# Synchronisation at the head of the TensorE weight-chunk loop in a fused two-block kernel (split-precision weight stream)

A Trainium2 kernel in raw Bass, reviewed for correctness before it was run.

## The reference

~~~python
import math
import jax, jax.numpy as jnp
from jax import lax
import numpy as np
D_MODEL = 2048
BATCH = 1
SEQ = 256
DEPTH = 1
N_BRANCHES = 3
POOL_WINDOWS = (2, 4, 8, 16)
N_POOL_GROUPS = 4
POOL_DIM = D_MODEL // 2
POOL_GROUP_DIM = POOL_DIM // N_POOL_GROUPS
CONV_DIM = D_MODEL // 2
CONV_WIDTH = 3
N_HEADS = 8
HEAD_DIM = 128
N_KV_HEADS = 2
GROUP = N_HEADS // N_KV_HEADS
ATTN_DIM = N_HEADS * HEAD_DIM
IDX_HEADS = 16
IDX_DIM = 64
TOPK_MAX = 256
Q_BLOCK = 128
NUM_BUCKETS = 32
MAX_EXACT = NUM_BUCKETS // 2
MAX_DISTANCE = 128
BRANCH_DIM = D_MODEL // 2
MLP_HIDDEN = 4 * D_MODEL
NORM_EPS = 1e-6
IN_SPLITS = (POOL_DIM, CONV_DIM, CONV_DIM, CONV_DIM, ATTN_DIM, N_KV_HEADS * HEAD_DIM,
             N_KV_HEADS * HEAD_DIM, IDX_HEADS * IDX_DIM, IDX_DIM, IDX_HEADS)
IN_WIDTH = sum(IN_SPLITS)
def _split_points():
    pts, acc = [], 0
    for w in IN_SPLITS[:-1]:
        acc += w
        pts.append(acc)
    return pts
def rmsnorm(x, g):
    xf = x.astype(jnp.float32)
    y = xf * lax.rsqrt(jnp.mean(jnp.square(xf), axis=-1, keepdims=True) + NORM_EPS)
    return (y * g.astype(jnp.float32)).astype(x.dtype)
def t5_bucket(dist):
    n = jnp.maximum(dist, 0)
    nf = jnp.maximum(n, 1).astype(jnp.float32)
    large = MAX_EXACT + (jnp.log(nf / MAX_EXACT) / math.log(MAX_DISTANCE / MAX_EXACT)
                         * (NUM_BUCKETS - MAX_EXACT)).astype(jnp.int32)
    large = jnp.minimum(large, NUM_BUCKETS - 1)
    return jnp.where(n < MAX_EXACT, n, large)
def pool_mixer(u, pool_w, pool_scale):
    B, S, _ = u.shape
    ug = u.astype(jnp.float32).reshape(B, S, N_POOL_GROUPS, POOL_GROUP_DIM)
    c0 = jnp.concatenate([jnp.zeros((B, 1, N_POOL_GROUPS, POOL_GROUP_DIM), jnp.float32),
                          jnp.cumsum(ug, axis=1)], axis=1)
    t = jnp.arange(S)
    win = jnp.array(POOL_WINDOWS, jnp.int32)
    lo = jnp.maximum(t[:, None] + 1 - win[None, :], 0)
    g_ar = jnp.arange(N_POOL_GROUPS)[None, :]
    window_sum = c0[:, 1:] - c0[:, lo, g_ar]
    cnt = (t[:, None] + 1 - lo).astype(jnp.float32)[None, :, :, None]
    d = window_sum / cnt - ug
    y = jnp.einsum('bsgc,gcd->bsgd', d, pool_w.astype(jnp.float32))
    return (y.reshape(B, S, POOL_DIM) * pool_scale.astype(jnp.float32)).astype(u.dtype)
def conv_mixer(u, gate_c, gate_b, conv_w):
    z = gate_c * u
    y = lax.conv_general_dilated(z, conv_w[:, None, :], window_strides=(1,),
                                 padding=[(CONV_WIDTH - 1, 0)],
                                 dimension_numbers=('NWC', 'WIO', 'NWC'),
                                 feature_group_count=CONV_DIM)
    return gate_b * y
def sparse_attention(q, k, v, q_idx, k_idx, w_idx, rel_bias):
    B, S = q.shape[0], q.shape[1]
    topk = min(TOPK_MAX, S // 4)
    nblk = S // Q_BLOCK
    key_pos = jnp.arange(S)
    k_idx32 = k_idx.astype(jnp.float32)
    table = rel_bias.astype(jnp.float32)
    def to_blocks(a):
        return jnp.moveaxis(a.reshape((B, nblk, Q_BLOCK) + a.shape[2:]), 1, 0)
    def block_fn(args):
        qb, qib, wb, blk = args
        q_pos = blk * Q_BLOCK + jnp.arange(Q_BLOCK)
        dots = jnp.einsum('bthd,bsd->bths', qib.astype(jnp.float32), k_idx32)
        score = jnp.einsum('bth,bths->bts', wb.astype(jnp.float32) * IDX_HEADS ** -0.5,
                           jax.nn.relu(dots))
        causal = key_pos[None, :] <= q_pos[:, None]
        score = jnp.where(causal[None], score, -jnp.inf)
        _, idx = lax.top_k(score, topk)
        k_sel = jax.vmap(lambda kb, ib: kb[ib])(k, idx)
        v_sel = jax.vmap(lambda vb, ib: vb[ib])(v, idx)
        qg = qb.reshape(B, Q_BLOCK, N_KV_HEADS, GROUP, HEAD_DIM).astype(jnp.float32)
        logits = jnp.einsum('btgrd,btkgd->btgrk', qg, k_sel.astype(jnp.float32)) * HEAD_DIM ** -0.5
        dist = q_pos[None, :, None] - idx
        bias = table[t5_bucket(dist)]
        bias = bias.reshape(B, Q_BLOCK, topk, N_KV_HEADS, GROUP).transpose(0, 1, 3, 4, 2)
        logits = jnp.where((dist >= 0)[:, :, None, None, :], logits + bias, -jnp.inf)
        p = jax.nn.softmax(logits, axis=-1)
        o = jnp.einsum('btgrk,btkgd->btgrd', p, v_sel.astype(jnp.float32))
        return o.reshape(B, Q_BLOCK, ATTN_DIM).astype(q.dtype)
    out = lax.map(block_fn, (to_blocks(q), to_blocks(q_idx), to_blocks(w_idx),
                             jnp.arange(nblk, dtype=jnp.int32)))
    return jnp.moveaxis(out, 0, 1).reshape(B, S, ATTN_DIM)
def first_inputs(seed: int = 0) -> dict:
    key = jax.random.key(seed)
    ks = jax.random.split(key, 13)
    def nrm(k, shape, scale):
        return jax.random.normal(k, shape, jnp.float32) * scale
    return {
        'x': nrm(ks[0], (BATCH, SEQ, D_MODEL), 1.0),
        'norm_gains': 1.0 + nrm(ks[1], (DEPTH, 4, D_MODEL), 0.05),
        'w_in': nrm(ks[2], (DEPTH, D_MODEL, IN_WIDTH), D_MODEL ** -0.5),
        'pool_w': nrm(ks[3], (DEPTH, N_POOL_GROUPS, POOL_GROUP_DIM, POOL_GROUP_DIM), POOL_GROUP_DIM ** -0.5),
        'pool_scale': 1.0 + nrm(ks[4], (DEPTH, POOL_DIM), 0.05),
        'conv_w': nrm(ks[5], (DEPTH, CONV_WIDTH, CONV_DIM), CONV_WIDTH ** -0.5),
        'rel_bias': nrm(ks[6], (NUM_BUCKETS, N_HEADS), 0.5),
        'w_branch': nrm(ks[7], (DEPTH, N_BRANCHES, BRANCH_DIM, D_MODEL), BRANCH_DIM ** -0.5),
        'w_gate': nrm(ks[8], (DEPTH, D_MODEL, N_BRANCHES * D_MODEL), D_MODEL ** -0.5),
        'b_gate': nrm(ks[9], (DEPTH, N_BRANCHES, D_MODEL), 0.1),
        'w_out': nrm(ks[10], (DEPTH, D_MODEL, D_MODEL), D_MODEL ** -0.5),
        'w_up': nrm(ks[11], (DEPTH, D_MODEL, MLP_HIDDEN), D_MODEL ** -0.5),
        'w_down': nrm(ks[12], (DEPTH, MLP_HIDDEN, D_MODEL), MLP_HIDDEN ** -0.5),
    }
def first_block(x, norm_gains, w_in, pool_w, pool_scale, conv_w, rel_bias, w_branch,
              w_gate, b_gate, w_out, w_up, w_down):
    B, S, D = x.shape
    pts = _split_points()
    for l in range(DEPTH):
        g = norm_gains[l]
        h = rmsnorm(x, g[0])
        proj = h @ w_in[l]
        (u_pool, u_conv, c_gate, b_gate_conv, q, k, v, qi, ki, wi) = jnp.split(proj, pts, axis=-1)
        y_pool = pool_mixer(u_pool, pool_w[l], pool_scale[l])
        y_conv = conv_mixer(u_conv, c_gate, b_gate_conv, conv_w[l])
        y_attn = sparse_attention(q.reshape(B, S, N_HEADS, HEAD_DIM),
                                  k.reshape(B, S, N_KV_HEADS, HEAD_DIM),
                                  v.reshape(B, S, N_KV_HEADS, HEAD_DIM),
                                  qi.reshape(B, S, IDX_HEADS, IDX_DIM), ki, wi, rel_bias)
        branches = jnp.stack([y_pool, y_conv, y_attn], axis=2)
        up = jnp.einsum('bsnc,ncd->bsnd', branches, w_branch[l])
        gates = jax.nn.sigmoid((h @ w_gate[l]).reshape(B, S, N_BRANCHES, D) + b_gate[l])
        mixed = jnp.sum(gates * up, axis=2) @ w_out[l]
        x = x + rmsnorm(mixed, g[1])
        h = rmsnorm(x, g[2])
        m = jnp.square(jax.nn.relu(h @ w_up[l])) @ w_down[l]
        x = x + rmsnorm(m, g[3])
    return x
CTX_LEN = 256
GRID_W = 64
ATT_W = (3 * D_MODEL) // 4
N_Q_HEADS = ATT_W // HEAD_DIM
N_KV_HEADS_2 = 4
Q_PER_KV = N_Q_HEADS // N_KV_HEADS_2
KV_W = N_KV_HEADS_2 * HEAD_DIM
FNET_W = D_MODEL // 4
N_FNET_GROUPS = 4
FNET_GROUP = FNET_W // N_FNET_GROUPS
ROPE_THETA = 10000.0
ROPE_AXIS_DIM = HEAD_DIM // 2
ROPE_NFREQ = ROPE_AXIS_DIM // 2
EPS = 1e-6
OFF_Q = 0
OFF_K = OFF_Q + ATT_W
OFF_V = OFF_K + KV_W
OFF_ZA = OFF_V + KV_W
OFF_UB = OFF_ZA + ATT_W
OFF_ZB = OFF_UB + FNET_W
OFF_GA = OFF_ZB + FNET_W
OFF_GB = OFF_GA + D_MODEL
IN_W = OFF_GB + D_MODEL
R_ZA = 0
R_UB = OFF_UB - OFF_ZA
R_ZB = OFF_ZB - OFF_ZA
R_GA = OFF_GA - OFF_ZA
R_GB = OFF_GB - OFF_ZA
def _rmsnorm(x, g):
    xf = x.astype(jnp.float32)
    y = xf * lax.rsqrt(jnp.mean(xf * xf, axis=-1, keepdims=True) + EPS)
    return (y * g.astype(jnp.float32)).astype(x.dtype)
def _modulate(h, shift, scale):
    return h * (1 + scale) + shift
def _heads(p, lo, n_heads):
    b, n, _ = p.shape
    return p[..., lo:lo + n_heads * HEAD_DIM].reshape(b, n, n_heads, HEAD_DIM)
def _axial_rope_tables(n_tokens):
    rows = n_tokens // GRID_W
    row_pos = jnp.repeat(jnp.arange(rows, dtype=jnp.float32), GRID_W)
    col_pos = jnp.tile(jnp.arange(GRID_W, dtype=jnp.float32), rows)
    inv = ROPE_THETA ** (-jnp.arange(ROPE_NFREQ, dtype=jnp.float32) / ROPE_NFREQ)
    ang = jnp.stack([row_pos[:, None] * inv, col_pos[:, None] * inv], axis=1)
    return jnp.cos(ang), jnp.sin(ang)
def _rope(x, cos, sin):
    b, n, h, _ = x.shape
    xf = x.astype(jnp.float32).reshape(b, n, h, 2, 2, ROPE_NFREQ)
    x1, x2 = xf[..., 0, :], xf[..., 1, :]
    cc, ss = cos[None, :, None], sin[None, :, None]
    out = jnp.stack([x1 * cc - x2 * ss, x2 * cc + x1 * ss], axis=-2)
    return out.reshape(b, n, h, HEAD_DIM).astype(x.dtype)
def _attention(q, k, v):
    b, n = q.shape[:2]
    nblk = n // Q_BLOCK
    qb = q.reshape(b, nblk, Q_BLOCK, N_KV_HEADS_2, Q_PER_KV, HEAD_DIM).transpose(1, 0, 2, 3, 4, 5)
    def block(qi):
        s = jnp.einsum('bqhgd,bkhd->bhgqk', qi, k, preferred_element_type=jnp.float32)
        w = jax.nn.softmax(s, axis=-1).astype(v.dtype)
        return jnp.einsum('bhgqk,bkhd->bqhgd', w, v)
    o = lax.map(block, qb)
    return o.transpose(1, 0, 2, 3, 4, 5).reshape(b, n, ATT_W)
def _fourier_mix(u):
    b, n, _ = u.shape
    ug = u.astype(jnp.float32).reshape(b, n, N_FNET_GROUPS, FNET_GROUP)
    y = jnp.fft.fftn(ug, axes=(1, 3), norm="ortho").real
    return y.reshape(b, n, FNET_W).astype(u.dtype)
def _merge(p_rest, attn, w_pa, w_pb, w_o):
    z_a = p_rest[..., R_ZA:R_UB]
    u_b = p_rest[..., R_UB:R_ZB]
    z_b = p_rest[..., R_ZB:R_GA]
    g_a = jax.nn.sigmoid(p_rest[..., R_GA:R_GB])
    g_b = jax.nn.sigmoid(p_rest[..., R_GB:])
    y_a = (attn * jax.nn.silu(z_a)) @ w_pa
    y_b = (_fourier_mix(u_b) * jax.nn.silu(z_b)) @ w_pb
    return (g_a * y_a + g_b * y_b) @ w_o
def second_inputs(seed: int = 0) -> dict:
    key = jax.random.key(seed)
    ks = jax.random.split(key, 16)
    f32 = jnp.float32
    nrm = lambda k, shape, s: jax.random.normal(k, shape, f32) * s
    return {
        "x": nrm(ks[0], (BATCH, SEQ, D_MODEL), 1.0),
        "c": nrm(ks[1], (BATCH, D_MODEL), 1.0),
        "ctx": nrm(ks[2], (BATCH, CTX_LEN, D_MODEL), 1.0),
        "c_ctx": nrm(ks[3], (D_MODEL,), 1.0),
        "w_ada": nrm(ks[4], (DEPTH, D_MODEL, 3 * D_MODEL), D_MODEL ** -0.5),
        "b_ada": nrm(ks[5], (DEPTH, 3 * D_MODEL), 0.01),
        "norm_g": 1.0 + nrm(ks[6], (DEPTH, D_MODEL), 0.01),
        "w_in": nrm(ks[7], (DEPTH, D_MODEL, IN_W), D_MODEL ** -0.5),
        "q_norm_g": 1.0 + nrm(ks[8], (DEPTH, HEAD_DIM), 0.01),
        "k_norm_g": 1.0 + nrm(ks[9], (DEPTH, HEAD_DIM), 0.01),
        "w_proj_a": nrm(ks[10], (DEPTH, ATT_W, D_MODEL), ATT_W ** -0.5),
        "w_proj_b": nrm(ks[11], (DEPTH, FNET_W, D_MODEL), FNET_W ** -0.5),
        "w_out": nrm(ks[12], (DEPTH, D_MODEL, D_MODEL), D_MODEL ** -0.5),
        "final_g": 1.0 + nrm(ks[13], (D_MODEL,), 0.01),
    }
def second_block(x, c, ctx, c_ctx, w_ada, b_ada, norm_g, w_in, q_norm_g, k_norm_g,
              w_proj_a, w_proj_b, w_out, final_g):
    n_lat = x.shape[1]
    cos, sin = _axial_rope_tables(n_lat)
    q_scale = HEAD_DIM ** -0.5
    silu_c = jax.nn.silu(c)
    silu_cc = jax.nn.silu(c_ctx)
    xs, cs = x, ctx
    for l in range(DEPTH):
        last = l == DEPTH - 1
        w_l = w_in[l]
        shift, scale, gate = jnp.split(silu_c @ w_ada[l] + b_ada[l], 3, axis=-1)
        shift_c, scale_c, gate_c = jnp.split(silu_cc @ w_ada[l] + b_ada[l], 3, axis=-1)
        h = _modulate(_rmsnorm(xs, norm_g[l]), shift[:, None], scale[:, None])
        hc = _modulate(_rmsnorm(cs, norm_g[l]), shift_c, scale_c)
        pc_kv = hc @ w_l[:, OFF_K:OFF_ZA]
        kc = _rmsnorm(_heads(pc_kv, 0, N_KV_HEADS_2), k_norm_g[l])
        vc = _heads(pc_kv, KV_W, N_KV_HEADS_2)
        p = h @ w_l
        q = _rope(_rmsnorm(_heads(p, OFF_Q, N_Q_HEADS), q_norm_g[l]), cos, sin) * q_scale
        k = _rope(_rmsnorm(_heads(p, OFF_K, N_KV_HEADS_2), k_norm_g[l]), cos, sin)
        v = _heads(p, OFF_V, N_KV_HEADS_2)
        attn = _attention(q, jnp.concatenate([k, kc], axis=1), jnp.concatenate([v, vc], axis=1))
        y = _merge(p[..., OFF_ZA:], attn, w_proj_a[l], w_proj_b[l], w_out[l])
        new_xs = xs + gate[:, None] * y
        if not last:
            qc = _rmsnorm(_heads(hc @ w_l[:, OFF_Q:OFF_K], 0, N_Q_HEADS), q_norm_g[l]) * q_scale
            attn_c = _attention(qc, kc, vc)
            yc = _merge(hc @ w_l[:, OFF_ZA:], attn_c, w_proj_a[l], w_proj_b[l], w_out[l])
            cs = cs + gate_c * yc
        xs = new_xs
    return _rmsnorm(xs, final_g)
def setup_inputs(seed=0):
    out = dict(first_inputs(seed))
    for name, value in second_inputs(seed + 1).items():
        if name != "x":
            out[name + "_2"] = value
    return out
def reference(
    x, norm_gains, w_in, pool_w, pool_scale, conv_w, rel_bias, w_branch, w_gate, b_gate, w_out,
    w_up, w_down, c_2, ctx_2, c_ctx_2, w_ada_2, b_ada_2, norm_g_2, w_in_2, q_norm_g_2,
    k_norm_g_2, w_proj_a_2, w_proj_b_2, w_out_2, final_g_2,
):
    x = first_block(
        x, norm_gains, w_in, pool_w, pool_scale, conv_w, rel_bias, w_branch, w_gate, b_gate,
        w_out, w_up, w_down,
    )
    return second_block(
        x, c_2, ctx_2, c_ctx_2, w_ada_2, b_ada_2, norm_g_2, w_in_2, q_norm_g_2, k_norm_g_2,
        w_proj_a_2, w_proj_b_2, w_out_2, final_g_2,
    )
_drawn_inputs = setup_inputs
def setup_inputs(seed=0):
    import zlib
    import numpy as np
    out = dict(_drawn_inputs(seed))
    spreads = {}
    factors = {'ctx_2': 5.758,
     'b_ada_2': 8.0,
     'norm_g_2': 8.0,
     'q_norm_g_2': 8.0,
     'k_norm_g_2': 8.0,
     'final_g_2': 5.563}
    for name, (base, spread) in spreads.items():
        noise = np.random.default_rng([zlib.crc32(name.encode()), seed]).standard_normal(out[name].shape)
        drawn = base * np.exp(spread * noise) if base else spread * noise
        out[name] = __import__('jax').numpy.asarray(drawn.astype(out[name].dtype))
    for name, factor in factors.items():
        out[name] = (out[name] * factor).astype(out[name].dtype)
    return out
~~~

## The kernel before

This version passed the check below.

Parts that the change does not touch are left out, as marked.

~~~python
import math
from collections import defaultdict
from contextlib import ExitStack
import numpy as np
import concourse.bass as bass
from concourse import mybir
from concourse.alu_op_type import AluOpType as ALU
ACT = mybir.ActivationFunctionType
AX = mybir.AxisListType.X
F32 = mybir.dt.float32
F32R = mybir.dt.float32r
D = 2048
EPS = 1e-6
KC = 2
NRAW = 5
NSPL = 4
AHEAD = 3
ATT_SCALE = 128 ** -0.5
BIG = 1e30
def constants():
    t = np.arange(256)
    pm = np.zeros((256, 4, 256), np.float64)
# ... lines 23 to 39 left out
    rc = np.tile(np.stack([co, co], 2).reshape(256, 128), (1, 4))
    rs = np.tile(np.stack([-si, si], 2).reshape(256, 128), (1, 4))
# ... lines 42 to 51 left out
RELEASES = {"copy": 2, "kk": 2, "vw": 2, "pool": 2, "cu": 2, "cc": 2, "cb": 2, "gate": 4, "br": 2, "wo": 2, "up": 2, "dn": 2,
# ... lines 53 to 110 left out
def program(nc, a, out, scratch_e, scratch_x):
    ctx = ExitStack()
    with ctx:
# ... lines 114 to 124 left out
        NQ = len(chunks)
# ... lines 126 to 294 left out
        X = bg("X", [128, 2, 2048], 8)
# ... lines 296 to 328 left out
        bank = [ctx.enter_context(nc.psum_tensor(f"ps{i}", [128, 512], F32)) for i in range(8)]
# ... lines 330 to 333 left out
        def sem(name):
            return ctx.enter_context(nc.semaphore("s_" + name))
        s_raw = [sem(f"raw{i}") for i in range(NRAW)]
        s_hi, s_lo, s_pe = sem("chunk_high"), sem("chunk_low"), sem("chunk_done")
        s_pair = [sem("pair0_read"), sem("pair1_read")]
        s_ada, s_adam, s_adav, s_a5 = sem("ada_block"), sem("ada_summed"), sem("ada_read"), sem("ada_row")
# ... lines 340 to 379 left out
        QK = ("kc", "k", "qq0", "qq1", "qq2")
        SILU = ("za0", "za1", "zb", "za2")
        ROWS = ("x0", "ctx", "x1", "x2")
# ... lines 383 to 388 left out
        def _(sp):
# ... lines 390 to 396 left out
            for i, (kind, m) in enumerate(loads):
# ... lines 398 to 405 left out
                if i >= NRAW:
                    was, mm = loads[i - NRAW]
                    if was == "w":
                        sp.wait_ge(s_lo, mm + 1)
                    else:
                        sp.wait_ge(s_ada, mm + 1)
# ... lines 412 to 514 left out
        def _(pe):
# ... lines 516 to 534 left out
                    kt, tt = 2 * kp + i // 2, i % 2
                    mm = pe.transpose(ps[:, 128 * i:128 * i + 128], src[:, tt, 128 * kt:128 * kt + 128], ident[:, :])
                mm.then_inc(s_turn, 1)
            def bias_row():
                pe.wait_ge(s_oneh, 16)
                pe.wait_ge(s_relb, 16)
                pe.matmul(bank[4][0:8, 0:384], a5[0:32, 0:8], oneh[0:32, :], start=True, stop=True).then_inc(s_erow, 1)
            def index_dots(u):
                tt, par, i = units[u]
                nh, nk = (2, 256) if tt else (4, 128)
                lo, ps = 64 * par, bank[4 + u % 2]
                if u == 0:
                    pe.wait_ge(s_pair[of["qi0"].pair], of["qi0"].after)
                    pe.wait_ge(s_pair[of["qi1"].pair], of["qi1"].after)
                    pe.wait_ge(s_pair[of["kk"].pair], of["kk"].after)
                    pe.wait_ge(s_erow_v, 1)
                if u >= 2:
                    pe.wait_ge(s_idxr, u - 1)
                for j in range(nh):
                    h = par + 2 * (nh * i + j)
                    mm = pe.matmul(ps[:, j * nk:(j + 1) * nk], qb[lo:lo + 64, h // 2, 128 * tt:128 * tt + 128], kid[lo:lo + 64, 0:nk],
                                   start=True, stop=True)
                mm.then_inc(s_idx, 1)
            def pool_window(g):
                if g == 0:
                    pe.wait_ge(s_pm, 16)
                if g % 2 == 0:
                    job = of[f"pool{g // 2}"]
                    pe.wait_ge(s_pair[job.pair], job.after)
                if g:
                    pe.wait_ge(s_psc, 2 * g)
                for ct in range(2):
                    for st in range(2):
                        o = 256 * (g % 2) + 128 * ct
                        mm = pe.matmul(bank[7][:, 256 * ct:256 * ct + 256], pu[:, st, o:o + 128], pm[:, st, g, :], start=st == 0, stop=st == 1)
                mm.then_inc(s_win, 1)
            def pool_weight(g):
                if g == 0:
                    pe.wait_ge(s_pw, 16)
                pe.wait_ge(s_winr, g + 1)
                for dt in range(2):
                    for ct in range(2):
                        mm = pe.matmul(bank[7][:, 256 * dt:256 * dt + 256], pw[:, g, ct, 128 * dt:128 * dt + 128],
                                       tmp[4][:, 256 * ct:256 * ct + 256], start=ct == 0, stop=ct == 1)
                mm.then_inc(s_pwm, 1)
            def bias_flip(i):
                if i == 0:
                    pe.wait_ge(s_flip, 16)
                    pe.wait_ge(s_idxr, 12)
                if i >= 2:
                    pe.wait_ge(s_bt, i - 1)
                pe.wait_ge(s_bt_in[i % 2], 16 * (i // 2 + 1))
                pe.matmul(bank[4 + i % 2][:, :], flip[:, :], tmp[4 + i % 2][:, :], start=True, stop=True).then_inc(s_btp, 1)
            def scores1(h):
                ps = bank[4 + h % 2]
                if h == 0:
                    pe.wait_ge(s_pair[of["q0"].pair], of["q0"].after)
                    pe.wait_ge(s_pair[of["q1"].pair], of["q1"].after)
                if h < 2:
                    pe.wait_ge(s_bt, 3 + h)
                else:
                    pe.wait_ge(s_ya, h - 1)
                pe.matmul(ps[:, 0:128], qb[:, h, 0:128], kt1[:, h // 4, 0:128], start=True, stop=True)
                pe.matmul(ps[:, 128:384], qb[:, h, 128:256], kt1[:, h // 4, 0:256], start=True, stop=True).then_inc(s_sc1, 1)
            def turn1(h):
                ps, p = bank[4 + h % 2], tmp[2 + 2 * (h % 2)]
                pe.wait_ge(s_p1, h + 1)
                for i in range(3):
                    mm = pe.transpose(ps[:, 128 * i:128 * i + 128], p[:, 128 * i:128 * i + 128], ident[:, :])
                mm.then_inc(s_tr1, 1)
            def values1(h):
                ps, p, g = bank[4 + h % 2], tmp[3 + 2 * (h % 2)], h // 4
                pe.wait_ge(s_trr1, h + 1)
                if h == 0:
                    pe.wait_ge(s_v1, 2)
                pe.matmul(ps[:, 0:256], v1[:, 0, 128 * g:128 * g + 128], p[:, 0:256], start=True, stop=False)
                pe.matmul(ps[:, 128:256], v1[:, 1, 128 * g:128 * g + 128], p[:, 256:384], start=False, stop=True).then_inc(s_av1, 1)
            def ada_sum(j):
                ps = bank[6]
                if j == 0:
                    pe.wait_ge(s_turned, 8)
                elif j == 8:
                    pe.wait_ge(s_trr2, 24)
                    pe.wait_ge(s_four, 4)
                    pe.wait_ge(s_att, 12)
                else:
                    pe.wait_ge(s_adav, j)
                pe.wait_ge(s_ada, 8 * j + 8)
                if j < 8:
                    for m in range(4):
                        for f in range(2):
                            mm = pe.matmul(ps[:, 2 * m + f:2 * m + f + 1], tmp[f][:, 128 * m:128 * m + 128], ones[:, 0:1], start=True, stop=True)
                else:
                    pe.matmul(ps[:, :], ones[:, :], tmp[j % 2][:, :], start=True, stop=False)
                    pe.wait_ge(s_a5, 16 * (j - 7))
                    mm = pe.matmul(ps[:, :], ones[0:1, :], a5[0:1, :], start=False, stop=True)
                mm.then_inc(s_adam, 1)
            def turn_qk(s, tt):
                ps, t1 = (bank[6 + tt], tmp[4 + tt]) if s == 0 else (bank[4 + tt], rot[tt])
                pe.wait_ge(s_rot, 2 * s + tt + 1)
                if s == 0:
                    pe.wait_ge(s_turned, 23 + tt)
                elif s == 1:
                    pe.wait_ge(s_turned, 29 + tt)
                elif s == 2:
                    pe.wait_ge(s_qkr, 3 + tt)
                elif s == 3:
                    pe.wait_ge(s_att, 3)
                    pe.wait_ge(s_trr2, 8)
                elif s == 4:
                    pe.wait_ge(s_att, 7)
                    pe.wait_ge(s_trr2, 16)
                for h in range(4):
                    mm = pe.transpose(ps[:, 128 * h:128 * h + 128], t1[:, 128 * h:128 * h + 128], ident[:, :])
                mm.then_inc(s_qkt, 1)
            def scores2(h):
                e = h % 2
                if h in (0, 4, 8):
                    pe.wait_ge(s_qkr, 6 + h // 2)
                if h == 0:
                    pe.wait_ge(s_pair[of["vx"].pair], of["vx"].after)
                    pe.wait_ge(s_turned, 32)
                elif h == 8:
                    pe.wait_ge(s_four, 4)
                if h >= 2:
                    pe.wait_ge(s_att, h - 1)
                    pe.wait_ge(s_trr2, 2 * h - 2)
                for tt in range(2):
                    ps = bank[4 + 2 * e + tt]
                    pe.matmul(ps[:, 0:256], qt[:, h, 128 * tt:128 * tt + 128], ktx[:, h // 3, :], start=True, stop=True)
                    mm = pe.matmul(ps[:, 256:512], qt[:, h, 128 * tt:128 * tt + 128], ktc[:, h // 3, :], start=True, stop=True)
                    mm.then_inc(s_sc2, 1)
            def turn2(h):
                e = h % 2
                for tt in range(2):
                    ps, p = bank[4 + 2 * e + tt], tmp[2 * e + tt]
                    pe.wait_ge(s_p2, 2 * h + tt + 1)
                    for i in range(4):
                        mm = pe.transpose(ps[:, 128 * i:128 * i + 128], p[:, 128 * i:128 * i + 128], ident[:, :])
                    mm.then_inc(s_tr2, 1)
            def values2(h):
                e, kv = h % 2, h // 3
                ps = bank[4 + 2 * e]
                for tt in range(2):
                    p = tmp[2 * e + tt]
                    pe.wait_ge(s_trr2, 2 * h + tt + 1)
                    for st in range(4):
                        vv = vx if st < 2 else vc
                        mm = pe.matmul(ps[:, 128 * tt:128 * tt + 128], vv[:, st % 2, 128 * kv:128 * kv + 128], p[:, 128 * st:128 * st + 128],
                                       start=st == 0, stop=st == 3)
                mm.then_inc(s_av2, 1)
            def fourier_t(g):
                if g == 0:
                    pe.wait_ge(s_fft, 32)
                    pe.wait_ge(s_pair[of["ub"].pair], of["ub"].after)
                    pe.wait_ge(s_att, 8)
                    pe.wait_ge(s_trr2, 16)
                else:
                    pe.wait_ge(s_ftr, g)
                for tt in range(2):
                    mm = pe.matmul(bank[6][:, :], ub[:, tt, 128 * g:128 * g + 128], cst[:, tt, :], start=tt == 0, stop=tt == 1)
                mm.then_inc(s_ft, 1)
            def fourier_d(g):
                pe.wait_ge(s_ftr, g + 1)
                if g:
                    pe.wait_ge(s_four, g)
                for i in range(2):
                    mm = pe.matmul(bank[7][:, 0:256], cdt[:, i, :], tmp[4][:, 256 * i:256 * i + 256], start=i == 0, stop=i == 1)
                mm.then_inc(s_fd, 1)
            parts = {"bias_row": bias_row, "index_dots": index_dots, "pool_window": pool_window, "pool_weight": pool_weight,
                     "bias_flip": bias_flip, "scores1": scores1, "turn1": turn1, "values1": values1, "ada_sum": ada_sum, "turn_x": turn_x,
                     "turn_qk": turn_qk, "scores2": scores2, "turn2": turn2, "values2": values2, "fourier_t": fourier_t, "fourier_d": fourier_d}
            def operand_wait(job, k):
                if job.x in ("x0", "ctx", "x1", "x2"):
                    pe.wait_ge(s_oper, 8 * ("x0", "ctx", "x1", "x2").index(job.x) + k // 2 + 1)
                elif job.x == "pool":
                    pe.wait_ge(s_plo, k // 2 + 1)
                elif job.x == "conv":
                    pe.wait_ge(s_clo, k // 2 + 1)
                elif job.x == "ya":
                    pe.wait_ge(s_ya, k + 2)
                elif job.x == "mix":
                    pe.wait_ge(s_mix, k // 2 + 1)
                elif job.x == "att":
                    pe.wait_ge(s_att, k + 2)
                elif job.x == "four":
                    pe.wait_ge(s_four, k + 2)
                elif job.x == "mg":
                    pe.wait_ge(s_mg, k // 2 + 1)
                else:
                    pe.wait_ge(s_hid, 8 * job.arg[0] + k // 2 + 1)
            def chunk(q):
                job, k = chunks[q]
                banks = pair_of(job)
                xh, xl = hi_of[job.x], lo_of[job.x]
                h, l = whi[q % NSPL], wlo[q % NSPL]
                if k == 0 and job.before:
                    pe.wait_ge(s_pair[job.pair], job.before)
                if job.fresh:
                    operand_wait(job, k)
                pe.wait_ge(s_lo, q + 1)
                for kk in range(KC):
                    ka, first, last = job.kt0 + k + kk, k + kk == 0, k + kk == job.nkt - 1
                    if job.mode == "T":
                        for tt in range(2):
                            o = banks[tt][:, 0:job.n]
                            th, tl = xh[:, ka, 128 * tt:128 * tt + 128], xl[:, ka, 128 * tt:128 * tt + 128]
                            pe.matmul(o, th, h[:, kk, 0:job.n], start=first, stop=False, skip_group_check=True)
                            pe.matmul(o, th, l[:, kk, 0:job.n], start=False, stop=False, skip_group_check=True)
                            mm = pe.matmul(o, tl, h[:, kk, 0:job.n], start=False, stop=last, skip_group_check=True)
                    else:
                        for m in range(job.n // 128):
                            o = banks[m // 2][:, 256 * (m % 2):256 * (m % 2) + 256]
                            wh, wl = h[:, kk, 128 * m:128 * m + 128], l[:, kk, 128 * m:128 * m + 128]
                            pe.matmul(o, wh, xh[:, ka, :], start=first and m % 2 == 0, stop=False, skip_group_check=True)
                            pe.matmul(o, wh, xl[:, ka, :], start=False, stop=False, skip_group_check=True)
                            mm = pe.matmul(o, wl, xh[:, ka, :], start=False, stop=last, skip_group_check=True)
                mm.then_inc(s_pe, 1)
            pe.wait_ge(s_va, 32)
            pe.wait_ge(s_ident, 16)
            pe.transpose(bank[7][:, 0:112], vst[0:112, :], ident[0:112, 0:112]).then_inc(s_vst, 1)
            for u in range(8):
                turn_x(u)
            pe.wait_ge(s_vb, 128)
            pe.wait_ge(s_turned, 8)
            pe.transpose(bank[7][:, 128:242], vsu[0:114, :], ident[0:114, 0:114]).then_inc(s_vsu, 1)
            for q in range(NQ):
                for name, arg in pe_at[q]:
                    parts[name](*arg)
                chunk(q)
        @block.scalar
        def _(act):
            def high(q):
                job, k = chunks[q]
                i, v = landed["w", q]
                act.wait_ge(s_raw[i], v)
                if q >= NSPL:
                    act.wait_ge(s_pe, q - NSPL + 1)
                act.activation(whi[q % NSPL][:, :, 0:job.n], raw[i][:, :, 0:job.n], ACT.Copy).then_inc(s_hi, 1)
            def square(src, junk, name, tt):
                act.activation(junk, src[:, tt, :], ACT.Square, accum_out=norm_col(name, tt)[0]).then_inc(s_sumsq, 1)
            def ctx_square(tt):
                if tt == 0:
                    act.wait_ge(s_ctxin, 16)
                else:
                    act.wait_ge(s_sumsq, 3)
                square(ctxs, ctxj[:, :], "ctx", tt)
            def x1_square(tt):
                act.wait_ge(s_x1, tt + 1)
                square(X, macc[:, tt, :], "x1", tt)
            def x2_square(tt):
                act.wait_ge(s_x2, tt + 1)
                square(X, macc[:, tt, :], "x2", tt)
            def turn_x(u):
                s, kp = u // 8, u % 8
                ps, tm = bank[4 + u % 4], tmp[2 + u % 2]
                act.wait_ge(s_turn, u + 1)
                if kp >= 2:
                    act.wait_ge(s_oper, u - 1)
                if u == 8:
                    act.wait_ge(s_acol, 1)
                elif u == 24:
                    act.wait_ge(s_dnsq, 8)
                for j in range(2):
                    kt = 2 * kp + j
                    scale = (vat[:, kt:kt + 1], acol[:, kt, 1:2], vat[:, 32 + kt:33 + kt], acol[:, kt, 0:1])[s]
                    bias = (0.0, abt[:, kt, 1:2], 0.0, abt[:, kt, 0:1])[s]
                    i = act.activation(tm[:, 256 * j:256 * j + 256], ps[:, 256 * j:256 * j + 256], ACT.Identity, bias=bias, scale=scale)
                i.then_inc(s_turned, 1)
            def index_relu(u):
                act.wait_ge(s_idx, u + 1)
                if u >= 2:
                    act.wait_ge(s_idxs, u - 1)
                act.activation(tmp[2 + u % 2][:, :], bank[4 + u % 2][:, :], ACT.Relu).then_inc(s_idxr, 1)
            def pool_window(g):
                act.wait_ge(s_win, g + 1)
                act.activation(tmp[4][:, :], bank[7][:, :], ACT.Copy).then_inc(s_winr, 1)
            def pool_scale(g):
                act.wait_ge(s_pwm, g + 1)
                if g:
                    act.wait_ge(s_plo, g)
                for dt in range(2):
                    c = 2 * g + dt
                    act.activation(tmp[5][:, 256 * dt:256 * dt + 256], bank[7][:, 256 * dt:256 * dt + 256], ACT.Copy,
                                   scale=vbt[:, c:c + 1]).then_inc(s_psc, 1)
                act.wait_ge(s_psc, 2 * g + 2)
                act.activation(op1h[:, 2 * g:2 * g + 2, :], half(tmp[5]), ACT.Copy).then_inc(s_phi, 1)
            def bias_flip(i):
                act.wait_ge(s_btp, i + 1)
                act.activation(bt[:, 2 * i:2 * i + 2, :], half(bank[4 + i % 2]), ACT.Copy).then_inc(s_bt, 1)
            def softmax1_exp(h):
                p, st = tmp[2 + 2 * (h % 2)], col(f"a1_{h}", 8)
                act.wait_ge(s_max1, h + 1)
                for tt in range(2):
                    L = p[:, 0:128] if tt == 0 else p[:, 128:384]
                    act.activation(L, L, ACT.Exp, bias=st[:, 2 + tt:3 + tt], accum_out=st[:, 4 + tt:5 + tt]).then_inc(s_exp1, 1)
            def turn1(h):
                act.wait_ge(s_tr1, h + 1)
                act.activation(tmp[3 + 2 * (h % 2)][:, 0:384], bank[4 + h % 2][:, 0:384], ACT.Copy).then_inc(s_trr1, 1)
            def values1(h):
                act.wait_ge(s_av1, h + 1)
                act.activation(yah[:, h, :], bank[4 + h % 2][:, 0:256], ACT.Copy).then_inc(s_yhi, 1)
            def scale_qk(s, tt):
                job, rs = of[QK[s]], norm_col(QK[s], tt)[1]
                t1 = tmp[4 + tt] if s == 0 else rot[tt]
                act.wait_ge(s_rstd, norm_no[QK[s], tt])
                act.wait_ge(s_pair[job.pair], job.before + tt + 1)
                for h in range(4):
                    x = t1[:, 128 * h:128 * h + 128]
                    i = act.activation(x, x, ACT.Copy, scale=rs[:, h:h + 1])
                i.then_inc(s_rot if s == 0 else s_qks, 1)
            def turn_qk(s, tt):
                ps = bank[6 + tt] if s == 0 else bank[4 + tt]
                dst = (ktc, ktx, qt, qt, qt)[s]
                h0 = (0, 0, 0, 4, 8)[s]
                act.wait_ge(s_qkt, 2 * s + tt + 1)
                act.activation(dst[:, h0:h0 + 4, 128 * tt:128 * tt + 128], ps[:, :].rearrange("p (h t) -> p h t", h=4), ACT.Copy).then_inc(s_qkr, 1)
            def softmax2_exp(h):
                e = h % 2
                for tt in range(2):
                    st = col(f"a2_{h}{tt}", 4)
                    act.wait_ge(s_max2, 2 * h + tt + 1)
                    if h >= 2 and tt == 0:
                        act.wait_ge(s_av2, h - 1)
                    act.activation(tmp[2 * e + tt][:, :], bank[4 + 2 * e + tt][:, :], ACT.Exp, bias=st[:, 1:2], scale=ATT_SCALE,
                                   accum_out=st[:, 2:3]).then_inc(s_exp2, 1)
            def turn2(h):
                e = h % 2
                for tt in range(2):
                    act.wait_ge(s_tr2, 2 * h + tt + 1)
                    act.activation(tmp[2 * e + tt][:, :], bank[4 + 2 * e + tt][:, :], ACT.Copy).then_inc(s_trr2, 1)
            def values2(h):
                act.wait_ge(s_atv, h + 1)
                act.activation(op1h[:, h, :], tmp[4 + h % 2][:, 0:256], ACT.Copy).then_inc(s_ahi, 1)
            def fourier_t(g):
                act.wait_ge(s_ft, g + 1)
                if g:
                    act.wait_ge(s_fd, g)
                else:
                    act.wait_ge(s_att, 7)
                act.activation(tmp[4][:, :], bank[6][:, :], ACT.Copy).then_inc(s_ftr, 1)
            def fourier_d(g):
                act.wait_ge(s_fv, g + 1)
                act.activation(op1h[:, 12 + g, :], tmp[5][:, 0:256], ACT.Copy).then_inc(s_fhi, 1)
            parts = {"ctx_square": ctx_square, "x1_square": x1_square, "x2_square": x2_square, "turn_x": turn_x, "index_relu": index_relu,
                     "pool_window": pool_window, "pool_scale": pool_scale, "bias_flip": bias_flip, "softmax1_exp": softmax1_exp,
                     "turn1": turn1, "values1": values1, "scale_qk": scale_qk, "turn_qk": turn_qk, "softmax2_exp": softmax2_exp, "turn2": turn2,
                     "values2": values2, "fourier_t": fourier_t, "fourier_d": fourier_d}
            def ep_copy(job, b0, b1):
                c = {"qi0": 0, "qi1": 4, "q0": 0, "q1": 4}[job.name]
                if job.name == "q0":
                    act.wait_ge(s_idx, 12)
                act.activation(qb[:, c:c + 2, :], half(b0), ACT.Copy).then_inc(s_pair[job.pair], 1)
            def ep_kk(job, b0, b1):
                act.activation(kt1[:, :, :], half(b0), ACT.Copy).then_inc(s_pair[job.pair], 1)
                act.activation(kid[:, :], b1[:, 0:256], ACT.Copy).then_inc(s_pair[job.pair], 1)
            def ep_vw(job, b0, b1):
                for tt, b in ((0, b0), (1, b1)):
                    act.activation(v1[:, tt, :], b[:, 0:256], ACT.Copy).then_inc(s_v1, 1)
            def ep_pool(job, b0, b1):
                if job.arg:
                    act.wait_ge(s_win, 2)
                for tt, b in ((0, b0), (1, b1)):
                    act.activation(pu[:, tt, :], b[:, :], ACT.Copy).then_inc(s_pair[job.pair], 1)
            def ep_cu(job, b0, b1):
                if job.arg:
                    act.wait_ge(s_pair[of["cb0"].pair], of["cb0"].after)
                for i, b in ((0, b0), (1, b1)):
                    act.activation(cu[:, 2 * i:2 * i + 2, :], half(b), ACT.Copy).then_inc(s_pair[job.pair], 1)
            def ep_cb(job, b0, b1):
                for i in range(2):
                    k = 8 + 4 * job.arg + 2 * i
                    act.wait_ge(s_pair[job.pair], job.before + i + 1)
                    act.activation(op1h[:, k:k + 2, :], half(tmp[2 + i]), ACT.Copy).then_inc(s_chi, 1)
            def ep_gate(job, b0, b1):
                n, c = job.arg
                g = gt[c % 2]
                if n == 0 and c < 2:
                    act.wait_ge(s_cy, 8)
                else:
                    was = of["b%d%d" % divmod(4 * n + c - 2, 4)]
                    if n == 0 or (n == 1 and c < 2):
                        act.wait_ge(s_pair[was.pair], was.after)
                    else:
                        act.wait_ge(s_brm, 2 * (4 * n + c - 2 - 4) + 2)
                for m in range(4):
                    v = 64 + 16 * n + 4 * c + m
                    b = (b0, b1)[m // 2]
                    act.activation(g[:, m, :], b[:, 256 * (m % 2):256 * (m % 2) + 256], ACT.Sigmoid, bias=vat[:, v:v + 1]).then_inc(s_pair[job.pair], 1)
            def ep_br(job, b0, b1):
                n, c = job.arg
                if n < 2:
                    return
                if c == 0:
                    act.wait_ge(s_pe, of["b13"].end)
                for i in range(2):
                    k = 4 * c + 2 * i
                    act.wait_ge(s_brm, 8 + 2 * c + i + 1)
                    act.activation(op1h[:, k:k + 2, :], mx[:, k:k + 2, :], ACT.Copy).then_inc(s_mixh, 1)
            def ep_wo(job, b0, b1):
                for tt, b in ((0, b0), (1, b1)):
# ... lines 936 to 1052 left out
        def _(v):
            own = Steps(s_dve)
            def low(q):
                job = chunks[q][0]
                x, h = raw[landed["w", q][0]][:, :, 0:job.n], whi[q % NSPL][:, :, 0:job.n]
                v.wait_ge(s_hi, q + 1)
                v.tensor_tensor(wlo[q % NSPL][:, :, 0:job.n], x, h.bitcast(F32), ALU.subtract).then_inc(s_lo, 1)
            summed = [0, 0]
            def ada(i):
# ... lines 1062 to 1462 left out
_INS = ["x", "norm_gains", "w_in", "pool_w", "pool_scale", "conv_w", "rel_bias", "w_branch", "w_gate", "b_gate",
        "w_out", "w_up", "w_down", "c_2", "ctx_2", "c_ctx_2", "w_ada_2", "b_ada_2", "norm_g_2", "w_in_2",
        "q_norm_g_2", "k_norm_g_2", "w_proj_a_2", "w_proj_b_2", "w_out_2", "final_g_2"]
def kernel(**inputs):
# ... lines 1467 to 1472 left out
    for name, v in given.items():
        arrays[f"in_{name}"] = v
        aps[name] = nc.dram_tensor(f"in_{name}", v.shape, mybir.dt.from_np(v.dtype), kind="ExternalInput").ap()
    out = nc.dram_tensor("out_dram", (1, 256, D), F32, kind="ExternalOutput").ap()
    se = nc.dram_tensor("scratch_e", (8, 384), F32).ap()
    sx = nc.dram_tensor("scratch_x", (256, D), F32).ap()
# ... lines 1479 to 1482 left out
~~~

## The change

The kernel streams the weight matrices of its jobs in chunks of two K-tiles. ScalarE rounds each chunk into a high part in `whi`, VectorE computes the remainder into `wlo`, and TensorE accumulates three products per output tile from those parts. The change trims the waits at the head of `chunk(q)`. TensorE now enters the matmuls on the accumulator-pair wait and the operand wait alone, which removes one semaphore stall per chunk from its instruction stream.

~~~diff
--- before.py
+++ after.py
@@ -731,9 +731,9 @@
                 if k == 0 and job.before:
                     pe.wait_ge(s_pair[job.pair], job.before)
                 if job.fresh:
                     operand_wait(job, k)
-                pe.wait_ge(s_lo, q + 1)
+                pass
                 for kk in range(KC):
                     ka, first, last = job.kt0 + k + kk, k + kk == 0, k + kk == job.nkt - 1
                     if job.mode == "T":
                         for tt in range(2):
~~~

## The check

The check is the build for the chip, then a run in the instruction-level simulator with its race detector on. The run must end, and the outputs must be finite and agree with the reference within bounds. The ways it can end:

A. it passes
B. a data race: two accesses to the same memory (SBUF, PSUM or DRAM) that nothing orders, a PSUM bank conflict among them
C. a semaphore race: a wait that different increments can meet, or an increment or clear that is not ordered with a wait and can change what the wait sees
D. deadlock or hang: instructions wait on each other for ever, whether the build finds the cycle, the simulator stops, or the run times out
E. NaN or inf turns up in an output or on the way
F. wrong values: finite, but they differ from the reference by more than the check allows
G. a read of memory that was never written or still holds another tile's data, or an access out of bounds
H. the build refuses the kernel: no space, an operand or instruction that the hardware rules do not allow, or a check of the builder such as low-precision accumulation
I. the chip stops the program with an error

## The review, before the run

**Weight split buffers, `whi` and `wlo` (four slots each, `NSPL = 4`).**
- ScalarE writes `whi[q % NSPL]` in `high(q)` and posts `s_hi`.
- VectorE waits `v.wait_ge(s_hi, q + 1)`, writes `wlo[q % NSPL]` and posts `s_lo`.
- TensorE reads both through `h, l = whi[q % NSPL], wlo[q % NSPL]`.

Before the change, `pe.wait_ge(s_lo, q + 1)` ordered both writes before the reads: the `wlo` write directly, and the `whi` write through VectorE's wait on `s_hi`. That line is now `pass`.

**Can another wait stand in for it?**
- `pe.wait_ge(s_pair[job.pair], job.before)` runs only at `k == 0` with a nonzero `before`. It speaks of an earlier epilogue on the same accumulator banks. It cannot cover later chunks of the job.
- `operand_wait(job, k)` runs only if `job.fresh`. It covers the activations (`s_oper`, `s_plo`, `s_mix` and so on). It could order a `wlo` write only where VectorE happens to issue `low(q)` before that operand's producer.
- The parts in `pe_at[q]` wait for their own data, at selected chunks only.
- Queue order does not help, because TensorE, ScalarE and VectorE are separate streams. The Trainium skill's architecture overview says engines synchronise only through semaphores.

**With numbers.** An `x0` job with 16 K-tiles has 8 chunks at `KC = 2`, which matches the stride of 8 in `s_oper`. Take a following job on the same operand that is not fresh, and its chunk q = 9.
- The slot is 9 % 4 = 1, last filled for chunk 5.
- `high(9)` waits `s_pe >= 6`, so ScalarE may write `whi[1]` as soon as chunk 5 is done.
- TensorE finishes chunk 8 and reads `whi[1]` with no wait inside `chunk`.
- No edge leads from `high(9)` or `low(9)` to those reads, and none leads from the reads back to the writes. The release for slot 1 counts chunk 5, not chunk 9.
- The same holds for `wlo[1]`, which VectorE rewrites after `s_hi >= 10`.

TensorE can therefore read chunk 5's weights, or a half-written slot. Lookahead does not close the gap: `AHEAD` is 3, and after its last useful wait TensorE can run through the rest of an 8-chunk job.

**First chunks.** Slots 0 to 3 are unwritten until `high` and `low` of chunks 0 to 3. The initial `turn_x` work and `s_oper` delay TensorE, and the first job is probably fresh. If ScalarE or VectorE schedules the operand work ahead of the split, chunk 0 could read NaN fill. The scheduling lists are not shown, so an uninitialised-read report remains possible.

**Checked and safe.**
- `raw`: SP still waits `sp.wait_ge(s_lo, mm + 1)` before reloading a slot, and VectorE still posts `s_lo`.
- Counts: `s_lo`, `s_hi` and `s_pe` still get one increment per chunk. A removed wait adds no blocking edge, so there is no deadlock.
- Semaphore ownership is unchanged. `s_pair` epilogues are still chained by `before` and `s_pe`, so no wait becomes ambiguous.
- Accumulator banks 0 to 3: the `k == 0` pair wait is intact, and `start` and `stop` are unchanged.
- Banks 4 to 7 and the attention, Fourier and pooling parts keep their own waits.
- Shapes, dtypes and allocation are untouched, so the build has nothing new to refuse.

**Numerics.** Stale weights would give wrong projections. The race detector should object to the unordered access before any final comparison.

**Least trust:** the reads of `h` and `l` in `chunk(q)` for jobs that are not fresh.

A 1%, B 83%, C 2%, D 1%, E 4%, F 3%, G 5%, H 0.5%, I 0.5%

Forecast: B

## The result

The version failed with a data race.

~~~text
RaceCondition: Single-core race (core 0)
READ(whi2_56) without proper synchronization with prior op WRITE(whi2_56) which is Activation instruction #22, but this READ is only synchronized with Activation instructions through #20.
Prior Instruction I-18160 : ACT Activation wait:S[s_raw2]>=16 out=[dt.float32r@whi2_56_set:[[1024, 128], [1, 1024]]] in=[dt.float32@raw2_51_set:[[1024, 128], [1, 1024]], 0, 1, 0] func=ActivationFunctionType.Copy  update:S[s_chunk_high]++1
Current Instruction I-2123 :  PE Matmult wait:S[s_x_operand]>=3 out=[dt.float32@ps0_set:[[512, 128], [1, 256]]] in=[dt.float32r@op0h_62_set+1024:[[4096, 128], [1, 256]], dt.float32r@whi2_56_set:[[1024, 128], [1, 128]]] start_tensor_calc=False stop_tensor_calc=False tile_size=(128, 128) tile_position=(0, 0) 
~~~

## Why

**The fault.** The change replaces `pe.wait_ge(s_lo, q + 1)` at the head of `chunk(q)` with `pass`. That line was the direct order between the writers of the weight split and its reader. VectorE's `low(q)` runs `v.wait_ge(s_hi, q + 1)` before it writes `wlo` and posts `s_lo`. One wait on `s_lo` therefore covered both ScalarE's write of `whi` and VectorE's write of `wlo`.

**Which trip the tool names.**
- The reader is a Matmult that waits `S[s_x_operand]>=3`. `operand_wait` asks for `8 * index + k // 2 + 1`. With `k` stepping by `KC = 2`, the value 3 means the operand `x0` (index 0) and `k = 4`.
- The offset of `op0h`, 1024, is four rows of 256 elements, so `ka = 4`, `kk = 0` and `kt0 = 0`. The output is the first 256 columns of `ps0`, so `m = 0`.
- The writer waits `S[s_raw2]>=16`, the first landing in raw slot 2, and fills `whi2`. At most three loads lie up to that one. The only chunk number up to 2 that maps to slot 2 under `q % NSPL` is 2.

The pair is therefore `high(2)` against the first matmul of chunk 2, `pe.matmul(o, wh, xh[:, ka, :], ...)`.

**Order of events.** For that matmul the wait shown is on the operand. By its count it says that four K-tiles' worth of activations and the next pair are ready. Nothing printed ties it to the weights. The tool finds TensorE ordered with ScalarE only through instruction #20. The write of `whi2` is #22, so it lies beyond what TensorE is known to have seen. The tool treats the write as the earlier access, so this run does not show that a stale value was read.

**Further edges lost.** The read of `wlo[q % NSPL]` loses its direct wait in the same way; the report stops at `whi2`. The removed wait also protected slot reuse. `high(6)` waits only for its raw slot and `s_pe >= 3`. Formerly `s_pe >= 3` implied that `low(2)` had finished reading `whi[2]`. Now TensorE may finish chunk 2 first. Behind the raw-slot wait stands SP's wait on the load five places earlier; if those five loads are all weights, that is `s_lo >= 2`, which covers `low(1)` and not `low(2)`. The load order is left out, so no printed line guarantees that VectorE has read `whi[2]` before ScalarE overwrites it.

**Repair.** Restore `pe.wait_ge(s_lo, q + 1)` in place of `pass`. That is the only line in the change, and the version holding it passed this check, so the earlier run supports it as a cure: it restores a real dependency. A wait on `s_hi` alone would order the reported read. It would leave `wlo`, and the reuse of `whi` against `low`, without the order that `s_lo` gave (not run). The pair wait, the operand wait and the matmul flags play no part in the repair.

**Not settled.** The producer of `s_oper` and the schedules of `high` and `low` are left out. The evidence does not show why chunks 0 and 1 were not reported, whether they were ordered by chance, or what values the outputs would have held.

## On a chip

Yes, harm is possible: TensorE could multiply by weights that ScalarE or VectorE has not finished writing, or by those of an earlier chunk, and give wrong sums. This rests on the code and on the Trainium skill's architecture page ("The Big Picture"), which says that engines run in parallel and meet only through semaphores. No chip run is shown, and whether the timing would expose it there is open.

## The review in hindsight

The forecast was right. What decided it was the search for a stand-in: each remaining wait was asked whether it speaks of weights, and "It covers the activations" closed the operand wait.

There are two real flaws. The review put the least trust in "jobs that are not fresh" and worked a reuse at chunk 9. The tool reported the first fill of a slot in chunk 2 of the `x0` job, with the operand wait in place. Working q = 2 would have raised it: `s_oper >= 3` counts operand tiles, and nothing printed ties that count to `high(2)`. The paragraph on first chunks weighed only a NaN or an uninitialised read there, though the same missing order is a race as well.

It also did not trace what the wait gave to the other engines. `s_pe` no longer implies that `low(q)` has read `whi`, so the release in `high(q)` is weakened for ScalarE against VectorE.

## What to carry to other kernels

When a wait is removed, list every buffer that its semaphore covered, directly and through the waits of the engine that posts it, and find for each a remaining line that orders the same write. A wait on one operand of a matmul does not by itself cover the other operand; trace what its producer had waited for. Check also the release in the other direction: a done-count posted by the consumer vouches for a third engine's read only if the consumer had waited, directly or through another engine, for that read. Count the first fill of each slot as well as its reuse.
